# A change to a kernel

A Trainium2 kernel in raw Bass. Each change is traced through the code before it is run; then its result is given, and at the end why.

## The inputs

From the reference program:

~~~python
D_MODEL = 2048
BATCH = 1
SEQ = 256
DEPTH = 1
POOL_WIDTH = 1024
POOL_GROUPS = 4
POOL_WINDOWS = (2, 4, 8, 16)
POOL_GROUP_DIM = POOL_WIDTH // POOL_GROUPS
CONF_WIDTH = 1024
CONF_KERNEL = 31
SCONV_WIDTH = 1024
SCONV_KERNEL = 3
N_BRANCH = 3
OFF_POOL = POOL_WIDTH
OFF_CONF = OFF_POOL + 2 * CONF_WIDTH
OFF_SCONV = OFF_CONF + 3 * SCONV_WIDTH
D_IN = OFF_SCONV + N_BRANCH * D_MODEL
D_FF = 5504
FFN_KERNEL = 3
EPS = 1e-6
DEPTH_2 = 2
GRID_W = 64
CTX_LEN = 256
HD = 64
H_A = 8
D_A = H_A * HD
H_B = 12
HKV_B = 4
D_B = H_B * HD
KV_B = HKV_B * HD
H_C = 6
NOPE_C = 128
ROPE_DIM = 64
QK_C = NOPE_C + ROPE_DIM
V_C = 128
D_C = H_C * V_C
Q_LORA = 768
KV_LORA = 512
D_MIX = D_A + D_B + D_C
N_IN = 3 * D_A + D_B + 2 * KV_B + Q_LORA + KV_LORA + ROPE_DIM + D_MIX
NA_ROWS = 8
NA_COLS = 16
SW_WINDOW = 128
SW_BLOCK = 128
Q_BLOCK = 128
ROPE_BASE = 10000.0
ADA_SCALE = 0.5
NEG_INF = -1e30
_drawn_inputs = setup_inputs
def setup_inputs(seed=0):
    out = dict(first_inputs(seed))
    for name, value in second_inputs(seed + 1).items():
        if name != "x":
            out[name + "_2"] = value
    return out
def setup_inputs(seed=0):
    import zlib
    import numpy as np
    out = dict(_drawn_inputs(seed))
    spreads = {}
    factors = {'gate_b': 8.0,
     'pool_scale': 2.673,
     'conf_conv_b': 4.894,
     'conf_ln_g': 3.374,
     'conf_ln_b': 8.0,
     'ctx_2': 3.242,
     'norm_w_2': 8.0,
     'b_ada_2': 8.0,
     'qn_a_2': 8.0,
     'kn_a_2': 8.0,
     'rpb_a_2': 8.0,
     'qn_b_2': 8.0,
     'kn_b_2': 8.0,
     'sink_b_2': 8.0,
     'qa_norm_2': 8.0,
     'kva_norm_2': 8.0,
     'w_qb_2': 4.386,
     'qn_c_2': 8.0,
     'kn_c_2': 8.0}
    for name, (base, spread) in spreads.items():
        noise = np.random.default_rng([zlib.crc32(name.encode()), seed]).standard_normal(out[name].shape)
        drawn = base * np.exp(spread * noise) if base else spread * noise
        out[name] = __import__('jax').numpy.asarray(drawn.astype(out[name].dtype))
    for name, factor in factors.items():
        out[name] = (out[name] * factor).astype(out[name].dtype)
    return out
~~~

## The kernel

This version passes the check below. Parts that the changes do not touch are left out, as marked.

~~~python
from contextlib import ExitStack
import numpy as np
import concourse.bass as bass
from concourse import mybir
F32 = mybir.dt.float32
F32R = mybir.dt.float32r
ALU = mybir.AluOpType
ACT = mybir.ActivationFunctionType
AX_X = mybir.AxisListType.X
P = 128
D = 2048
S = 256
# ... lines 13 to 16 left out
QW = 8 * P
# ... lines 18 to 52 left out
def weave(quarters, mods, before=0, lags=(0, 1, 2)):
# ... lines 54 to 82 left out
ROW_WEAVE = {name: weave([2] * len(m), m) for name, m in ROW_MODS.items()}
# ... lines 84 to 147 left out
        elif name in ("z0", "z1"):
            l = int(name[1])
            own = {pos for e in Z_WEAVE[l] for pos, _ in e["pre"] + e["mods"]}
        elif name in ROW_WEAVE or name in ("c1", "out0"):
# ... lines 152 to 185 left out
def repeat(eng, count, body, peel=0):
# ... lines 187 to 198 left out
def build(nc, stream, xT, ctxT, params, consts, natten, out):
    c_dram = nc.dram_tensor("c_dram", (2, P * KD), F32, kind="Internal").ap()
    resid = nc.dram_tensor("resid_dram", (P, KD * 2 * S), F32, kind="Internal").ap()
    KIB = 1024
    at = {}
    top = [(nc.sbuf_base + 31) // 32 * 32]
    def region(name, size):
        at[name] = top[0]
# ... lines 207 to 226 left out
    X = sb("X", [KD, 2 * S], F32, "x")
# ... lines 228 to 231 left out
    qkv = sb("qkv", [12, 2 * S], F32, "q")
# ... lines 233 to 269 left out
    sq = sb("sq", [4, 2 * S], F32, "work", 0)
# ... lines 271 to 284 left out
    csq = sb("csq", [4, 2 * S], F32, "q", 12 * KIB)
# ... lines 286 to 292 left out
    with ExitStack() as ctx:
        psum = ctx.enter_context(nc.psum_tensor("psum", [P, 8, 512], F32))
        def sem(name):
            return ctx.enter_context(nc.semaphore(name))
# ... lines 297 to 300 left out
        psum_free = sem("psum_free")
# ... lines 302 to 313 left out
        h1_hi = sem("h1_hi")
        h1_lo = sem("h1_lo")
        gate_scaled = sem("gate_scaled")
        ctx_in = sem("ctx_in")
        vector_stage = sem("vector_stage")
# ... lines 319 to 324 stand in the diff
        cat_tmp = sem("cat_tmp")
        cat_hi = sem("cat_hi")
        cat_lo = sem("cat_lo")
        sig_ready = sem("sig_ready")
        sig_used = sem("sig_used")
# ... lines 330 to 396 left out
        jobs = []
        src_no = cat_no = pair_no = 0
        def job(name, srcs, n, width, scale=(), cat=(), after=None, roped=False, eps=EPS, at_=None, pairs=None):
            nonlocal src_no, cat_no, pair_no
            jobs.append(dict(name=name, srcs=srcs, n=n, width=width, scale=scale, cat=cat, after=after,
                             roped=roped, no=len(jobs), src0=src_no, cat0=cat_no, eps=eps, at=at_, pairs=pairs,
                             pair0=pair_no))
            src_no += len(srcs)
            cat_no += len(cat)
            pair_no += KD // 2 if pairs else 0
        def whole(ap):
            return (ap, ones, 0, P)
# ... lines 409 to 411 left out
        def split_no(j):
            return sum(jobs[i]["name"] in SPLIT for i in range(j))
        JOBS_OF = {}
        def group(name, fill):
            a = len(jobs)
            fill()
            JOBS_OF[name] = range(a, len(jobs))
        def rst_of(j, p0=0, p1=P):
            w = jobs[j]["width"]
            if jobs[j]["at"]:
                return jobs[j]["at"][1][p0:p1]
            return cq_rst[p0:p1, 0:w] if jobs[j]["name"] == "cq" else rst[p0:p1, j % 2, 0:w]
        def sum_of(j):
            if jobs[j]["at"]:
                c = jobs[j]["at"][0]
                return psum[:, 7, c:c + S]
            return psum[:, 4 + j % 2, 0:jobs[j]["width"]]
        def by_token(j):
            return jobs[j]["name"] == "hx1"
        hx1_factor = stat[:, 20:22]
        def running(name, acc, c, dst, pairs=None, eps=EPS):
            job(name, [whole(acc)], D, S, eps=eps, at_=(c, dst), pairs=pairs)
        group("norm1", lambda: job("norm1", [whole(X[:, k, 0:S]) for k in range(KD)], D, S))
        group("ln", lambda: job("ln", [whole(ln_sum[:, 1, :])], BR, S, at_=(0, rst[:, 1, 0:S])))
        group("norm2", lambda: running("norm2", racc[:, 0, 0:S], 0, rst[:, 0, 0:S]))
        group("hc0", lambda: running("hc0", racc[:, 0, S:2 * S], S, rst[:, 0, S:2 * S], (0, 1)))
        group("hx0", lambda: running("hx0", racc[:, 1, 0:S], 0, rst[:, 1, 0:S], (0, 0), EPS * EPS))
        group("final", lambda: running("final", racc[:, 1, S:2 * S], S, fin_rst[:, :]))
# ... lines 440 to 445 stand in the diff
                group("hc1", lambda: running("hc1", racc[:, 0, S:2 * S], S, fin_rst[:, :], (1, 1)))
            def heads(base, count, pname, width, roped):
                for k in range(count):
                    ap = qkv[:, base + k, 0:width]
                    job(pname, [(ap, halves, 0, P)], HD, width, scale=[(ap, pv(pname, l), 0, P)], roped=roped)
            def ga():
                heads(0, 4, "qn_a", chunks_w(l), False)
                heads(4, 4, "kn_a", 2 * S, False)
            group(f"a{l}", ga)
            def gb():
                heads(0, 6, "qn_b", chunks_w(l), True)
                heads(6, 2, "kn_b", 2 * S, True)
# ... lines 458 to 464 stand in the diff
            group(f"ckv{l}", lambda: lora("ckv", 6, 4, "kva_norm", ckvcat, 0))
            group(f"cq{l}", lambda: lora("cq", 0, 6, "qa_norm", hcat, 10))
        for l in range(LAYERS):
            layer_jobs(l)
        ropes, ROPES_OF = [], {}
        for l in range(LAYERS):
            for name, targets in ((f"b{l}", [qkv[:, k, 0:S] for k in range(8)]),
                                  (f"kpe{l}", [cqk[:, KR, 0:S]]),
# ... lines 473 to 476 left out
        for l in range(LAYERS):
            for name, src, base, count in ((f"a{l}", qkv, 8, 4), (f"b{l}", qkv, 8, 2), (f"c{l}", qkv, 0, 6)):
                VTS_OF[name] = range(len(vts), len(vts) + count)
                vts += [(src[:, base + k, :], k * P) for k in range(count)]
        def projections(name, l):
            w = chunks_w(l)
            tiles_, items = [], {}
            def at_(u, *item):
                items.setdefault(u, []).append(item)
            def heads_at(js, tile0):
                for n, j in enumerate(js):
                    t = tile0 + n
                    lag = 3 if l and name == "a" else 2
                    at_(t + lag, "sum", j, 0, 1)
                    at_(t + lag, "fin", j)
                    if jobs[j]["roped"]:
                        at_(t + 3, "rope", ROPES_OF[f"{name}{l}"][n])
                    at_(t + 1, "sq", j, 0, 1, t)
                    at_(t + 1, "sqlo", j)
            if name in "ab":
                nt = 12 if name == "a" else 10
                nq_, nv_ = (4, 4) if name == "a" else (6, 2)
                for t in range(nt):
                    at = ROW_WEAVE["a0"][t]["pos"] if name + str(l) == "a0" else 2 * t
                    tiles_.append((Q0[f"{name}{l}"] + at, 2, 8, hcat, 0, w if t < nq_ else 2 * S, qkv, t))
                heads_at(JOBS_OF[f"{name}{l}"], 0)
                for n, v in enumerate(VTS_OF[f"{name}{l}"]):
                    at_(nt - nv_ + n + 2, "vt", v, nt - nv_ + n)
            else:
                for t in range(11):
                    tiles_.append((Q0[f"c{l}"] + (C1_WEAVE if l else ROW_WEAVE["c0"])[t]["pos"], 2, 8, hcat, 0, 2 * S if t < 5 else w, qkv, t + 6 if t < 5 else t - 5))
                for t in range(12):
                    tiles_.append((Q0[f"kvb{l}"] + t, 1, 4, ckvcat, 0, 2 * S, cqk if t < 6 else qkv, KN + t if t < 6 else t - 6))
                for t in range(9):
# ... lines 511 to 525 stand in the diff
                for m in range(7):
                    at_(k0 + 3 + m, "cat", cq, m)
                n0 = CSQS * l
                at_(k0, "csq", n0)
                at_(k0 + 2, "col", n0)
                for h in range(H_C):
                    at_(k0 + 1 + h, "csq", n0 + 1 + h)
                    at_(k0 + 2 + h, "col", n0 + 1 + h)
                for g in range(3):
                    at_(k0 + 3 + 2 * g, "kfin", g)
                    at_(k0 + 4 + 2 * g, "spread", g)
                for n, v in enumerate(VTS_OF[f"c{l}"]):
                    at_(q0_ + n, "vt", v, v0 + n)
                for i in range(9):
                    at_(q0_ + i + 1, "csq", n0 + 7 + i)
                    at_(q0_ + i + 2, "col", n0 + 7 + i)
                    if i % 3 == 0:
# ... lines 543 to 549 stand in the diff
            return tiles_, [items.get(u, []) for u in range(steps)]
        CSQS = 16
        csqs = []
        for l in range(LAYERS):
            w_ = chunks_w(l)
            csqs.append(dict(l=l, src=qkv[:, 10, :], sel=halves[:, 0:1], col=24, width=2 * S, group=0, tile=4, psum=False))
            for h in range(H_C):
                csqs.append(dict(l=l, src=cqk[:, KN + h, :], sel=ones[:, 0:1], col=4 * (h % 2), width=2 * S, group=h // 2,
                                 tile=11 + h, psum=False))
            for i in range(9):
                t, m = i // 3, i % 3
                if m == 0:
                    csqs.append(dict(l=l, src=psum[:, BANK[T0[f"qb{l}"] + i], 0:w_], sel=halves[:, 0::HD],
                                     col=40, width=w_, group=3 + t, tile=23 + i, psum=True))
                else:
                    csqs.append(dict(l=l, src=cqk[:, 2 * t + m - 1, 0:w_], sel=ones[:, 0:1], col=32 + 4 * (m - 1), width=w_,
# ... lines 566 to 570 left out
        Y_PLACE = KD - Y_EARLY
        tiles_of_c = [projections("c", l)[0] for l in range(LAYERS)]
        def copied(first, t):
            return first + t + 1 + BANKS
        pairs, PAIRS_OF = [], {}
        biases = []
        def pair_of(l, kind, c, qt):
            q0 = P * qt
            ctx_q = qt >= 2
            k0, nk = (S, S) if ctx_q else (0, 2 * S)
            u = dict(no=len(pairs), kind=kind, c=c, nk=nk, k0=k0, q0=q0, bias=None, swa=None, sink=None,
                     scale=(QK_C if kind == "c" else HD) ** -0.5)
            halves_ = [slice(HD * a, HD * a + HD) for a in range(2)]
            if kind == "a":
                u.update(qk=[[(qkv[r, c, q0:q0 + P], qkv[r, 4 + c, k0:k0 + nk]) for r in halves_]], v=[P * c, P * c + HD],
# ... lines 586 to 589 left out
            elif kind == "b":
                t = c // 3
                u.update(qk=[[(qkv[r, c, q0:q0 + P], qkv[r, 6 + t, k0:k0 + nk]) for r in halves_]], v=[P * t, P * t + HD],
# ... lines 593 to 596 left out
            else:
                u.update(qk=[[(cqk[:, 2 * c + a, q0:q0 + P], cqk[:, KN + 2 * c + a, k0:k0 + nk]) for a in range(2)],
                             [(cqk[r, QROPE + c, q0:q0 + P], cqk[r, KR + c, k0:k0 + nk]) for r in halves_]],
# ... lines 600 to 611 left out
        def beside(kind, l):
            n, slots = len(PAIRS_OF[f"{kind}{l}"]), 4 * Z_SPLIT[l]["ab".index(kind) + 1]
            at = {2 + -(-p * (slots - 3) // (n + 1)): p for p in range(n + 2)}
            assert len(at) == n + 2 and max(at) < slots
            z0 = sum(Z_SPLIT[l][:"ab".index(kind) + 1])
            for s, p in at.items():
                assert p < 2 or pairs[PAIRS_OF[f"{kind}{l}"][p - 2]]["c"] + (0 if kind == "a" else 4) < z0 + (s - 2) // 4
            return at
        PIECE = {"pooled": 0, "sconv": 8, "acc": 16, "ffn": 32}
# ... lines 621 to 631 left out
        def _(sp):
# ... lines 633 to 654 left out
            def load(n0, i):
                for k in range(SLOTS):
                    n = n0 + SLOTS * i + k
                    sp.wait_ge(weights_used, n + 1)
                    src = stream[n] if isinstance(n, int) else \
                        stream[bass.ds(n, 1)].rearrange("a p c -> p (a c)")
                    sp.dma_start(raw[:, k, :], src).then_inc(raw_in[k], 16)
# ... lines 662 to 681 left out
        def _(act):
# ... lines 683 to 696 left out
            def squares(j, a, b):
                J = jobs[j]
                if J["name"] in SPLIT:
                    n, i = J["src0"], 2 * (split_no(j) % 2)
                    act.wait_ge(sq_used, n - (j > 0 and jobs[j - 1]["name"] in SPLIT))
                    act.activation(sq[:, i, 0:J["width"]], J["srcs"][0][0], ACT.Square)
                    act.drain()
                    act.activation(sq_hi[:, i + 1, 0:J["width"]], sq[:, i, 0:J["width"]], ACT.Copy).then_inc(sq_split, 1)
                    return
                for m in range(a, b):
                    ap, _, p0, p1 = J["srcs"][m]
                    n = J["src0"] + m
                    if n >= 4:
# ... lines 710 to 715 stand in the diff
                act.activation(r, r, ACT.Sqrt).then_inc(sqrt_ready, 1)
            def cat_hi_part(J, m):
                _, parts, cat, k = J["cat"][m]
                n = J["cat0"] + m
                act.wait_ge(cat_tmp, n + 1)
                for a, b, _, shift in parts:
                    if shift is None:
                        last = act.activation(cat[:, k, a:b], tmp[:, n % 2, a:b], ACT.Copy)
                    else:
                        last = act.activation(cat[:, k, a:b], tmp[:, n % 2, a:b], ACT.Identity, bias=shift)
                last.then_inc(cat_hi, 1)
            def run_job(j):
                J = jobs[j]
                if J["after"]:
                    act.wait_ge(vector_stage, STAGE[J["after"]])
                squares(j, 0, len(J["srcs"]))
                root(j)
                for m in range(len(J["cat"])):
                    cat_hi_part(J, m)
            def piece(n, nb, cat, k, c0):
                act.wait_ge(piece_ready, n + nb + 1)
                act.activation(pick(cat, k, c0, c0 + S), tmp[:, n % 2, 0:S], ACT.Copy).then_inc(piece_hi, 1)
            def of_tile(func, dst, bank, s, d, no, nb, bias=0.0, width=S, scale=1.0, c0=0, done=sig_ready):
                act.wait_ge(weights_used, s + d + SLOTS + 1)
                act.wait_ge(sig_used, no + nb + 1)
                act.activation(dst[:, no % 2, 0:width], psum[:, bank, c0:c0 + width], func, bias=bias,
                               scale=scale).then_inc(done, 1)
            def square(no, ring, d, srcs, scales):
                for m, (ap, scale) in enumerate(zip(srcs, scales)):
                    last = act.activation(rsq[:, ring, S * m:S * m + S], ap(), ACT.Square, scale=scale)
                last.then_inc(rsq_ready, 1)
            def pair(j, m):
                l, c = jobs[j]["pairs"]
                n = jobs[j]["pair0"] + m
# ... lines 750 to 794 left out
            for k in range(16):
                hi(C0["pool"] + k + AHEAD)
                if k % 2 == 1:
# ... lines 798 to 803 left out
                    act.drain().then_inc(psum_free, 1)
# ... lines 805 to 870 left out
            def y_hi(l, g):
# ... lines 872 to 875 left out
                at = (a + Y_PLACE) % KD
                act.activation(hcat[:, at:at + b - a, 0:chunks_w(l)], X[:, a:b, 0:chunks_w(l)], ACT.Copy).then_inc(ycat_hi, 1)
# ... lines 878 to 893 left out
            def ffn(weave_, c0, cb, n, g=0, at_=None, wide=None):
                for t, e in enumerate(weave_):
                    if wide is not None and 0 < t <= 2 * n:
                        ts = T0["ffn"] + 32 * wide + t - 1
                        act.wait_ge(weights_used, SQ[c0 + weave_[t - 1]["cpos"] + 1] + SLOTS + 1)
                        act.wait_ge(psum_free, BANKS + ts - 1)
# ... lines 900 to 907 left out
                    elif 0 < t <= 2 * n:
# ... lines 909 to 948 left out
            def projected(name, l):
                tiles_, items = projections(name, l)
                first = T0[f"{name}{l}"]
                for u, (s, nq) in enumerate(t[0:2] for t in tiles_):
                    hi(SQ.index(s) + AHEAD)
                    if name == "a" and l:
                        for m in [m for some in A1_PAIRS[u:u + 1] for m in some if m < KD // 2]:
                            pair(JOBS_OF["hc1"][0], m)
                    for_heads(items[u], first, l)
                    if nq == 2:
# ... lines 959 to 965 stand in the diff
                        n, C = it[1], csqs[it[1]]
                        if n == CSQS * l:
                            ckv = jobs[JOBS_OF[f"ckv{l}"][0]]
                            act.wait_ge(cat_lo, ckv["cat0"] + len(ckv["cat"]))
                        if C["psum"]:
                            act.wait_ge(weights_used, tiles_of_c[l][C["tile"]][0] + SLOTS + 1)
                        else:
                            act.wait_ge(psum_free, copied(first, C["tile"]))
                        if n >= 4:
                            act.wait_ge(csq_used, n - 3)
                        act.activation(csq[:, n % 4, 0:C["width"]], C["src"], ACT.Square).then_inc(csq_ready, 1)
                    elif it[0] in ("kfin", "qfin"):
                        col_root(l, it[1] + (3 if it[0] == "qfin" else 0))
                    elif it[0] == "vt":
# ... lines 980 to 982 left out
                                       psum[:, 7, :].rearrange("p (t c) -> p t c", t=4),
                                       ACT.Copy).then_inc(vt_used, 1)
                    elif it[0] == "cat" and it[2] < len(jobs[it[1]]["cat"]):
                        cat_hi_part(jobs[it[1]], it[2])
# ... lines 987 to 992 stand in the diff
                act.wait_ge(max_ready, no + 1)
                if no >= 2:
                    act.wait_ge(t_ready, no - 1)
                for h in range(2):
# ... lines 997 to 1012 left out
            def gate(l, z):
                name, t = Z_TILE[l][z]
                of_tile(ACT.Tanh, tmp, BANK[T0[name] + t], SQ[C0[name] + 2 * t + 1], 0, SIG[f"z{l}"] + z, 0,
                        width=chunks_w(l), scale=0.5)
            def z_beside(kind, l, carry):
                name, us = f"z{kind}{l}", PAIRS_OF[f"{kind}{l}"]
                at = beside(kind, l)
                z0 = sum(Z_SPLIT[l][:"ab".index(kind) + 1])
                n = Z_SPLIT[l]["ab".index(kind) + 1]
                for s in range(4 * n):
                    p = at[s] if s in at else len(us) + 1
# ... lines 1024 to 1034 left out
            for l in range(LAYERS):
# ... lines 1036 to 1052 left out
                for t, todo in enumerate(Z_CONV[l]):
                    for c in todo:
# ... lines 1055 to 1085 left out
        def _(vec):
# ... lines 1087 to 1103 left out
            def cat_lo_part(J, m):
                ap, parts, cat, k = J["cat"][m]
# ... lines 1106 to 1114 left out
            def deviation(j):
                J = jobs[j]
                r, s = (hx1_factor, psum[:, 6, 0:2]) if by_token(j) else (rst_of(j), sum_of(j))
                vec.wait_ge(sq_used, J["src0"] + len(J["srcs"]))
# ... lines 1119 to 1131 left out
            def cat_chunk(j, m):
                J = jobs[j]
                if m < len(J["cat"]):
                    ap, parts, cat, k = J["cat"][m]
# ... lines 1136 to 1173 left out
            vec.sem_inc(psum_free, BANKS)
# ... lines 1175 to 1192 left out
            def conf(i):
                for k in range(8):
# ... lines 1195 to 1206 left out
                    elif k % 4 == 1:
                        tile_done(s, d)
                        vec.tensor_tensor(half[:, 1, :], ps, rst_of(norm1), ALU.mult).then_inc(psum_free, 1)
                    else:
                        tile_done(s, d)
                        vec.tensor_tensor(half[:, 0, :], ps, rst_of(norm1), ALU.mult).then_inc(psum_free, 1)
# ... lines 1213 to 1239 left out
            for k in range(16):
                lo(C0["pool"] + k + AHEAD)
                if k % 2 == 1:
# ... lines 1243 to 1248 left out
                    shift, m, src = 1, 0, u
                    while shift < POOL_WINDOWS[t // 2]:
# ... lines 1251 to 1253 left out
                        shift, src = 2 * shift, upad[:, m, :]
# ... lines 1255 to 1262 left out
            def sconv(i):
                for k in range(24):
# ... lines 1265 to 1272 left out
                    if k % 6 == 3:
# ... lines 1274 to 1276 left out
                        vec.tensor_tensor(half[:, 0, :], psum[:, bank, 0:S], sig[:, no % 2, :],
                                          ALU.mult).then_inc(psum_free, 2)
# ... lines 1279 to 1285 left out
                    if k % 6 == 5:
# ... lines 1287 to 1289 left out
                        vec.tensor_tensor(tmp[:, n % 2, 0:S], psum[:, bank, 0:S], half[:, 1, :],
                                          ALU.mult).then_inc(psum_free, 1)
# ... lines 1292 to 1296 left out
            for k in range(2):
                lo(C0["mix"] + k + AHEAD)
                for m in range(4):
                    t = 4 * k + m
                    vec.wait_ge(mixed_hi, t + 1)
                    vec.scalar_tensor_tensor(hcat[:, KB + t, 3 * S:4 * S], psum[:, BANK[T0["mix"] + t], 0:S],
                                             pv("pool_scale", t), hcat[:, KB + t, S:2 * S].bitcast(F32), ALU.mult,
                                             ALU.subtract).then_inc(psum_free, 1)
            vec.drain().then_inc(mixed_lo, 1)
            def branch(name):
                def body(i):
                    for k in range(24):
                        s, d = Q0[name] + k, 24 * i
                        lo(C0[name] + k + AHEAD, d)
                        if k % 3 == 1:
                            t = k // 3
                            vec.wait_ge(right_ready, SIG[name] - SIG["br_c"] + t + 8 * i + 1)
                            vec.tensor_tensor(right[:, t % 2, :], psum[:, (T0[name] + 2 * t) % BANKS, 0:S],
                                              right[:, t % 2, :], ALU.add).then_inc(psum_free, 1)
                            vec.drain().then_inc(logit_ready, 1)
                        if k % 3 == 2:
                            t = k // 3
                            no = SIG[name] + t
                            acc = pick(X, 8 * i + t, S, 2 * S)
# ... lines 1321 to 1323 left out
                            vec.tensor_tensor(dst, psum[:, (T0[name] + 2 * t + 1) % BANKS, 0:S], sig[:, no % 2, :],
                                              ALU.mult).then_inc(psum_free, 1)
# ... lines 1326 to 1330 left out
                            else:
                                n = PIECE["acc"] + t
                                vec.wait_ge(piece_lo, n + 8 * i + 1)
                                vec.tensor_tensor(tmp[:, n % 2, 0:S], acc, dst, ALU.add).then_inc(piece_ready, 1)
# ... lines 1335 to 1376 left out
            def y_lo(l, g):
                a, b = YCAT[g]
                w, at = chunks_w(l), (a + Y_PLACE) % KD
                vec.wait_ge(ycat_hi, len(YCAT) * l + g + 1)
                vec.tensor_tensor(hcat[:, at:at + b - a, 2 * S:2 * S + w], X[:, a:b, 0:w],
                                  hcat[:, at:at + b - a, 0:w].bitcast(F32), ALU.subtract).then_inc(ycat_lo, 1)
# ... lines 1383 to 1420 left out
            def add_both(bank, j):
# ... lines 1422 to 1424 left out
                vec.tensor_tensor(xj, psum[:, bank, S:2 * S], xj, ALU.add).then_inc(psum_free, 1)
                vec.drain().then_inc(x_tile, 1)
            def add_up(bank, j):
                xj = pick(X, j, 0, S)
                vec.tensor_tensor(xj, psum[:, bank, 0:S], xj, ALU.add).then_inc(psum_free, 1)
# ... lines 1430 to 1432 left out
            def add_halves(bank, j):
# ... lines 1434 to 1436 left out
                vec.tensor_tensor(xj, psum[:, bank, S:2 * S], xj, ALU.add).then_inc(psum_free, 1)
# ... lines 1438 to 1477 left out
            def ffn(weave_, c0, q0, t0, cb, block0, n, g=0, at_=None, wide=None):
                for t, e in enumerate(weave_):
# ... lines 1480 to 1485 left out
                    if t < 2 * n:
# ... lines 1487 to 1489 left out
                        if wide is None:
                            vec.tensor_tensor(up[:, :], psum[:, (t0 + t) % BANKS, 0:S], rst_of(JOBS_OF["norm2"][0]),
                                              ALU.mult).then_inc(psum_free, 1)
                        else:
                            vec.wait_ge(up_right, 2 * FF_GROUP * (wide - 1) + t + 1)
                            vec.tensor_tensor(up[:, :], psum[:, (t0 + t) % BANKS, 0:S], tmp[:, t % 2, S:2 * S],
                                              ALU.add).then_inc(psum_free, 1)
# ... lines 1497 to 1568 left out
            def square_low(j):
                w, i = jobs[j]["width"], 2 * (split_no(j) % 2)
                vec.wait_ge(sq_split, split_no(j) + 1)
                vec.tensor_tensor(sq_hi[:, i, 0:w], sq[:, i, 0:w], sq_hi[:, i + 1, 0:w].bitcast(F32),
                                  ALU.subtract).then_inc(sq_ready, 1)
            def projected(name, l):
                tiles_, items = projections(name, l)
                for u, (s, nq) in enumerate(t[0:2] for t in tiles_):
# ... lines 1577 to 1596 left out
                    if name == "c" and u >= 23 and (u - 23) % 3 == 0:
                        vec.wait_ge(csq_ready, CSQS * l + 7 + u - 23 + 1)
                        vec.tensor_scalar(dst[:, j, 0:w], ps, pv("qn_cr", l), None, ALU.mult).then_inc(psum_free, 1)
                        vec.drain().then_inc(rope_in, 1)
                    else:
                        vec.tensor_copy(dst[:, j, 0:w], ps).then_inc(psum_free, 1)
# ... lines 1603 to 1684 left out
            def z_done(l, z):
# ... lines 1686 to 1688 left out
                vec.scalar_tensor_tensor(X[:, z, 0:w], tmp[:, no % 2, 0:w], 1.0, psum[:, BANK[T0[name] + t], 0:w], ALU.add,
                                         ALU.mult).then_inc(psum_free, 1)
                vec.drain().then_inc(sig_used, 1)
            def z_beside(kind, l, carry):
                name, us = f"z{kind}{l}", PAIRS_OF[f"{kind}{l}"]
                at = beside(kind, l)
# ... lines 1695 to 1721 left out
            for l in range(LAYERS):
# ... lines 1723 to 1768 left out
                def out_tile(l, j, bank, s, d):
# ... lines 1770 to 1780 left out
                    if l:
# ... lines 1782 to 1784 left out
                        vec.scalar_tensor_tensor(xj, psum[:, bank, S:2 * S], g, xj, ALU.mult, ALU.add).then_inc(psum_free, 1)
# ... lines 1786 to 1790 left out
                    last.then_inc(psum_free, 1)
                def row_products(e):
                    for pos, a in e["mods"]:
                        s, (j, n, half_) = Q0["out0"] + pos, OUT_ROWS[a]
                        vec.wait_ge(raw_in[s % SLOTS], 16 * (s // SLOTS + 1))
                        for c in range(n):
                            part = gate_half[:, c, a // 2:a // 2 + 1]
# ... lines 1798 to 1827 left out
        def _(pe):
            def weight(c, col, n=P):
                return whi[:, c % HI_SLOTS, col:col + n], wlo[:, SQ[c] % SLOTS, col:col + n]
            def tile(s, d, ts, td, cat, c0, loff, width, nq=2, nch=8, k0=0, ready=None, beside_=None, rows=(), rows_made=None, made=0):
                pe.wait_ge(psum_free, FREE[ts] + td)
# ... lines 1833 to 1850 left out
            def wide_tile(s, d, ts, td, c0, k0=0, ready=None):
                pe.wait_ge(psum_free, FREE[ts] + td)
# ... lines 1853 to 1864 left out
            def tiles(name, count, step, cat, c0, loff, width, skip=0, k0=0, wide=False):
# ... lines 1866 to 1871 left out
                if not skip:
                    repeat(pe, count // step, body)
                else:
                    body(0, skip)
                    with pe.Fori(1, count // step) as i:
# ... lines 1877 to 1895 left out
            def first_two(name, ready):
                s, t, width = C0[name], T0[name], S
                pe.wait_ge(psum_free, FREE[t + 1])
                def one(tile_, kk):
                    h, l_ = weight(s + 2 * tile_ + kk // 8, P * (kk % 8))
                    dst = psum[:, (t + tile_) % BANKS, 0:width]
                    pe.matmul(dst, h, hcat[:, kk, 0:width], start=(kk == 0), stop=False)
                    pe.matmul(dst, h, hcat[:, kk, 2 * S:2 * S + width], start=False, stop=False)
                    return pe.matmul(dst, l_, hcat[:, kk, 0:width], start=False, stop=(kk == KD - 1))
# ... lines 1905 to 1918 left out
            def pair_ready(j, kk):
                if kk % 2 == 0:
                    pe.wait_ge(h_lo, jobs[j]["pair0"] + kk // 2 + 3)
# ... lines 1922 to 1931 left out
            def sums(j, a, b):
                J = jobs[j]
                w = J["width"]
                dst = sum_of(j)
                if J["at"]:
                    pe.wait_ge(stat_ready, j)
                elif a == 0 and j >= 2:
                    pe.wait_ge(stat_ready, j - 1)
                if J["name"] in SPLIT:
                    i = 2 * (split_no(j) % 2)
                    pe.wait_ge(sq_ready, J["src0"] + 1)
                    pe.matmul(dst, halves_r[:, :], sq_hi[:, i + 1, 0:w], start=True, stop=False)
                    pe.matmul(dst, halves_r[:, :], sq_hi[:, i, 0:w], start=False, stop=True).then_inc(sq_used, 1)
                    return
                for m in range(a, b):
# ... lines 1947 to 1953 stand in the diff
                sums(j, 0, len(jobs[j]["srcs"]))
            def cat_ready(j):
                J = jobs[j]
                pe.wait_ge(cat_lo, J["cat0"] + len(J["cat"]))
            pe.sem_inc(weights_used, SLOTS)
            HC = (hcat, 0, 2 * S, S)
            pe.wait_ge(psum_free, 1)
# ... lines 1961 to 1980 left out
            for k in range(2):
                s = C0["mix"] + k
                pe.wait_ge(lo_ready, s + 1)
                for m in range(4):
                    t = 4 * k + m
                    pe.wait_ge(psum_free, FREE[T0["mix"] + t])
                    dst = psum[:, BANK[T0["mix"] + t], 0:S]
                    for c in range(2):
                        h, l_ = weight(s, P * (2 * m + c))
                        src = thirdcat[:, 2 * (t // 2) + c, :]
                        pe.matmul(dst, h, src[:, 0:S], start=(c == 0), stop=False)
                        pe.matmul(dst, h, src[:, S:2 * S], start=False, stop=False)
                        last = pe.matmul(dst, l_, src[:, 0:S], start=False, stop=(c == 1))
                last.then_inc(weights_used, 1)
            def branch(name, cat, c0, loff, k0):
                def body(i):
                    for t in range(8):
                        s, ts = C0[name] + 24 * i + 3 * t, T0[name] + 16 * i + 2 * t
                        wide_tile(s, 0, ts, 0, 0)
                        tile(s + 2, 0, ts + 1, 0, cat, c0, loff, S, nq=1, k0=k0)
# ... lines 2001 to 2004 left out
            def ln_at(t):
# ... lines 2006 to 2008 left out
                elif t == 7:
                    run_job(JOBS_OF["ln"][0])
            pe.wait_ge(piece_lo, PIECE["acc"] + 2)
# ... lines 2012 to 2016 left out
            wide_tile(C0["wo"], 0, T0["wo"], 0, S, ready=lambda q: pe.wait_ge(piece_lo, PIECE["acc"] + 8 * q + 8 + 2))
# ... lines 2018 to 2022 left out
            def down_tile(s, d, ts, td, nch):
                pe.wait_ge(psum_free, FREE[ts] + td)
# ... lines 2025 to 2028 left out
            def late(q0, d, t0, td, nch, ready, halved):
                for first in (True, False):
                    if not first:
                        ready()
                    for t in range(LATE):
                        if first:
                            pe.wait_ge(psum_free, t0 + t + td + 1)
# ... lines 2036 to 2080 left out
            def projected(name, l):
                tiles_, items = projections(name, l)
                first = T0[f"{name}{l}"]
                for u, (s, nq, nch, cat, k0, w) in enumerate(t[0:6] for t in tiles_):
# ... lines 2085 to 2088 left out
                    if name == "a" and l and u == 4:
                        ready = lambda q: pe.wait_ge(h_lo, jobs[JOBS_OF["hc1"][0]]["pair0"] + 4 * q + 4 + 2)
# ... lines 2091 to 2100 left out
            def for_heads(todo, first, l):
                for it in todo:
                    if it[0] == "sum":
                        sums(it[1], it[2], it[3])
                    elif it[0] == "col":
# ... lines 2106 to 2108 left out
                        if n == CSQS * l:
                            pe.wait_ge(stat_ready, JOBS_OF[f"cq{l}"][0] + 1)
# ... lines 2111 to 2117 left out
                    elif it[0] == "spread":
# ... lines 2119 to 2122 left out
                        else:
                            pe.wait_ge(rot_used, ROPES_OF[f"kpe{l}"][0] + 1)
# ... lines 2125 to 2138 left out
                    elif it[0] == "vt":
                        n, t = it[1], it[2]
                        pe.wait_ge(psum_free, copied(first, t))
# ... lines 2142 to 2186 left out
            def z_beside(kind, l, carry):
                name, us = f"z{kind}{l}", PAIRS_OF[f"{kind}{l}"]
                at = beside(kind, l)
# ... lines 2190 to 2201 left out
            def token_sums(j):
                J = jobs[j]
                pe.wait_ge(stat_ready, j)
                pe.wait_ge(sq_ready, J["src0"] + 1)
# ... lines 2206 to 2210 left out
                last.then_inc(sq_used, 1)
# ... lines 2212 to 2217 left out
            def last_out0(c, quarters=(0, 1), between=None):
                s, bank = C0["out0"] + OUT_WEAVE[-1]["cpos"], 5 if c else BANK[T0["out0"] + KD - 1]
                if not c:
                    pe.wait_ge(psum_free, FREE[T0["out0"] + KD - 1])
# ... lines 2222 to 2235 left out
            def out_chunks(l, t, a, b, rows=()):
                s, ts, w = C0[f"out{l}"] + 2 * t, T0[f"out{l}"] + t, chunks_w(l)
                dst = psum[:, BANK[ts], 0:w]
                if a == 0:
                    pe.wait_ge(psum_free, FREE[ts])
                for kk in range(a, b):
                    if kk in (a, 8):
                        pe.wait_ge(lo_ready, s + kk // 8 + 1)
                    if kk in [first for first, _ in YCAT]:
                        pe.wait_ge(ycat_lo, len(YCAT) * l + sum(first <= kk for first, _ in YCAT))
# ... lines 2246 to 2259 left out
            for l in range(LAYERS):
                w = chunks_w(l)
                e = Z_WEAVE[l][0]
                if l == 0:
                    pe.wait_ge(h_lo, jobs[JOBS_OF["hc0"][0]]["pair0"] + KD // 2 + 2)
                    pe.wait_ge(psum_free, T0["z0"] + 2)
# ... lines 2266 to 2286 left out
                pe.wait_ge(psum_free, BANKS + 1 + max(t for t in q_tiles if BANK[t] in (S_BANK, S_BANK + 1)))
# ... lines 2288 to 2318 left out
        def _(pool):
            def piece(n, nb, cat, k, c0, loff):
                pool.wait_ge(piece_hi, n + nb + 1)
                pool.tensor_tensor(pick(cat, k, c0 + loff, c0 + loff + S), tmp[:, n % 2, 0:S],
                                   pick(cat, k, c0, c0 + S).bitcast(F32), ALU.subtract).then_inc(piece_lo, 1)
# ... lines 2324 to 2362 left out
            def add_square(no, ring, d, acc):
                pool.wait_ge(rsq_ready, no + d + 1)
                pool.tensor_tensor(acc, acc, rsq[:, ring, 0:acc.shape[-1]], ALU.add)
# ... lines 2366 to 2370 left out
            pool.drain().then_inc(sq_ready, 1)
            for t in range(KD):
                piece(PIECE["acc"] + t, 0, hcat, t, S, 2 * S)
# ... lines 2374 to 2381 left out
            pool.drain().then_inc(sq_ready, 1)
# ... lines 2383 to 2388 left out
            pool.drain().then_inc(sq_ready, 1)
# ... lines 2390 to 2414 left out
            pool.drain().then_inc(sq_ready, 2)
# ... lines 2416 to 2424 left out
            def crow0_load(half_):
                src = c_dram[:, QW * half_:QW * half_ + QW].unsqueeze(0).to_broadcast([P, 2, QW])
                pool.dma_start(crow0[:, :, :], src).then_inc(crow0_in, 16)
            def square_low(j):
                w, i = jobs[j]["width"], 2 * (split_no(j) % 2)
# ... lines 2430 to 2435 stand in the diff
                pool.dma_start(r, X[:, :, 0:S]).then_inc(spilled, 16)
                if l == 0:
                    pool.wait_ge(c_stored, 16)
                    crow0_load(0)
                else:
                    pool.dma_start(crow1[:, :], c_dram[0].unsqueeze(0).to_broadcast([P, P * KD])).then_inc(crow1_in, 16)
                for j in JOBS_OF["a1"] if l else ():
                    square_low(j)
                pool.wait_ge(vt_used, VTS_OF[f"a{l}"][1] + 1)
                biases_in(f"a{l}")
                for j in JOBS_OF["b1"] if l else ():
                    square_low(j)
# ... lines 2448 to 2453 stand in the diff
                    pool.dma_start(crow[:, :], c_dram[0].unsqueeze(0).to_broadcast([P, P * KD])).then_inc(crow_in, 16)
                for a, b, done in ((0, 8, 4), (8, KD, len(YCAT))):
                    pool.wait_ge(ycat_lo, len(YCAT) * l + done)
                    pool.dma_start(X[:, a:b, 0:S], r[:, a:b, :]).then_inc(resid_in[a // 8], 16)
                    if l == 0:
                        pool.dma_start(X[:, a:b, S:2 * S], ctxT[:, a:b, :]).then_inc(resid_in[a // 8], 16)
                if l == 0:
# ... lines 2461 to 2464 left out
                    pool.drain().then_inc(sq_ready, 1)
                    add_square(RS["out0"] + KD, KD % 2, 0, racc[:, 0, S:2 * S])
                    pool.drain().then_inc(sq_ready, 1)
# ... lines 2468 to 2473 left out
def _stream(w):
# ... lines 2475 to 2508 left out
    for l in range(LAYERS):
        u = w["w_in_2"][l]
        qa, ka, va, qb, kb, vb, cq, ckv, kpe, z = np.split(
            u, [512, 1024, 1536, 2304, 2560, 2816, 3584, 4096, 4160], axis=1)
        zq = _quarters(np.concatenate([z[:, :512], _heads(z[:, 512:1280], 1), z[:, 1280:]], axis=1))
        na, nb = Z_SPLIT[l][0], sum(Z_SPLIT[l][:2])
# ... lines 2515 to 2519 left out
        cw = _quarters(np.concatenate([ckv, kpe, kpe, cq], axis=1))
# ... lines 2521 to 2527 left out
        put(_quarters(np.concatenate([part for t in range(0, H_C, 2) for part in (
# ... lines 2529 to 2616 left out
~~~

## The check

Each version is built for the chip and then run in the instruction-level simulator with its race detector on. The run must end, and the outputs must be finite and agree with the reference within bounds. A version can fail by a data race, a semaphore race, a deadlock, NaN or inf, wrong values, a read of memory that it has not written, or a refusal by the build. The simulator fills memory that was never written with NaN and refuses most reads of bytes that still belong to an earlier tile. The race detector takes semaphore waits and drains, with what follows from them, as order. Queue order serves between TensorE's matmuls and transposes, except in the row-tile case below; on another engine it does not order a compute instruction's write after an earlier compute instruction's read, whatever the distance. It also counts as data races, when nothing orders them, two engines on one PSUM bank and 32-partition quadrant, reads included; two matmuls from different row tiles of one tiling mode into one bank and quadrant; and two Pool instructions in which different Q7 cores both read or both write the same 16 partitions, the cores being counted from each operand's start partition. A wait on an engine's compute instruction covers its earlier compute instructions. Most reads of SBUF or PSUM bytes last written under another tensor's name are refused, padding included.

## Change 1, to the kernel above

~~~diff
--- before.py
+++ after.py
@@ -319,6 +319,8 @@
         sq_ready = sem("sq_ready")
         sq_used = sem("sq_used")
         sq_split = sem("sq_split")
+        part_ready = sem("part_ready")
+        part_used = sem("part_used")
         halves_in = sem("halves_in")
         stat_ready = sem("stat_ready")
         sqrt_ready = sem("sqrt_ready")
@@ -440,6 +442,9 @@
         def chunks_w(l):
             return 2 * S if l == 0 else S
         QROPE, KN, KR = 6, 9, 15
+        LORA_SUMS = {"ckv": (3,), "cq": (2, 3)}
+        LORA_ADDS = {"ckv": (0, 3), "cq": (3, 4)}
+        LORA_BASE = {"ckv": 6, "cq": 0}
         def layer_jobs(l):
             if l:
                 group("hx1", lambda: running("hx1", racc[:, 0, 0:S], 0, psum[:, 7, 0:S], (1, 0)))
@@ -458,7 +463,7 @@
             group(f"b{l}", gb)
             def lora(name, base, count, pname, cat, first):
                 w = chunks_w(l) if name == "cq" else 2 * S
-                srcs = [whole(qkv[:, base + k, 0:w]) for k in range(count)]
+                srcs = [whole(sq[:, n, 0:w]) for n in LORA_SUMS[name]]
                 pieces = [(qkv[:, base + k, 0:w], [(0, w, pv(pname, count * l + k), None)], cat, first + k)
                           for k in range(count)]
                 job(name, srcs, P * count, w, cat=pieces)
@@ -511,15 +516,16 @@
                     tiles_.append((Q0[f"qb{l}"] + t, 1, 6, hcat, 10, w, cqk, QROPE + t // 3 if t % 3 == 0 else 2 * (t // 3) + t % 3 - 1))
                 k0, v0, q0_ = 11, 17, 23
                 ckv, cq = JOBS_OF[f"ckv{l}"][0], JOBS_OF[f"cq{l}"][0]
-                at_(4, "sq", ckv, 0, 4, 3)
-                at_(5, "sum", ckv, 0, 4)
+                for m in range(4):
+                    at_(m + 1, "part", ckv, m, l, m)
+                at_(5, "sum", ckv, 0, 1)
                 at_(5, "fin", ckv)
                 for m in range(5):
                     at_(6 + m, "cat", ckv, m)
-                at_(9, "sq", cq, 0, 3, 7)
-                at_(10, "sum", cq, 0, 3)
-                at_(k0, "sq", cq, 3, 6, 10)
-                at_(k0 + 1, "sum", cq, 3, 6)
+                for m in range(6):
+                    at_(6 + m, "part", cq, m, l, 5 + m)
+                at_(k0, "sum", cq, 0, 1)
+                at_(k0 + 1, "sum", cq, 1, 2)
                 at_(k0 + 1, "fin", cq)
                 at_(k0 + 1, "kpe")
                 at_(k0 + 2, "rope", ROPES_OF[f"kpe{l}"][0])
@@ -543,7 +549,7 @@
                         at_(q0_ + i + 2, "rope", ROPES_OF[f"qc{l}"][i // 3])
                     if i % 3 == 2:
                         at_(q0_ + i + 2, "qfin", i // 3)
-            order = ("sum", "kpe", "fin", "rope", "vt", "cat", "col", "kfin", "spread", "qfin", "sq", "csq", "sqlo")
+            order = ("sum", "kpe", "fin", "rope", "vt", "cat", "col", "kfin", "spread", "qfin", "sq", "part", "csq", "sqlo")
             for u in items:
                 items[u].sort(key=lambda it: order.index(it[0]))
             steps = max(len(tiles_), max(items) + 1)
@@ -710,6 +716,21 @@
                         after = J["src0"] if j and jobs[j - 1]["name"] in SPLIT else 0
                         act.wait_ge(sq_used, max(n - 3, after))
                     act.activation(sq[p0:p1, n % 4, 0:J["width"]], ap, ACT.Square).then_inc(sq_ready, 1)
+            def lora_square(j, m, l):
+                J = jobs[j]
+                a0, adds = LORA_ADDS[J["name"]]
+                src = qkv[:, LORA_BASE[J["name"]] + m, 0:J["width"]]
+                if m == 0:
+                    act.activation(J["srcs"][0][0], src, ACT.Square).then_inc(part_ready, 1)
+                elif m <= adds:
+                    a = 7 * l + a0 + m - 1
+                    if a >= 2:
+                        act.wait_ge(part_used, a - 1)
+                    act.activation(sq[:, a % 2, 0:J["width"]], src, ACT.Square).then_inc(part_ready, 1)
+                else:
+                    act.wait_ge(part_used, 7 * l + a0 + adds)
+                    act.wait_ge(sq_used, J["src0"] + 1)
+                    act.activation(J["srcs"][1][0], src, ACT.Square).then_inc(sq_ready, 1)
             def root(j):
                 act.wait_ge(stat_ready, j + 1)
                 r = hx1_factor if by_token(j) else rst_of(j)
@@ -959,7 +980,7 @@
                         hi(SQ.index(s) + 1 + AHEAD)
                 return items[len(tiles_):]
             def for_heads(todo, first, l):
-                for it in sorted(todo, key=lambda it: it[0] not in ("sq", "csq")):
+                for it in sorted(todo, key=lambda it: it[0] not in ("sq", "part", "csq")):
                     if it[0] == "fin":
                         root(it[1])
                     elif it[0] == "csq":
@@ -987,6 +1008,9 @@
                     elif it[0] == "sq":
                         act.wait_ge(psum_free, copied(first, it[4]))
                         squares(it[1], it[2], it[3])
+                    elif it[0] == "part":
+                        act.wait_ge(psum_free, copied(first, it[4]))
+                        lora_square(it[1], it[2], l)
             def probabilities(no):
                 u = pairs[no]
                 b, nk = 2 * (no % 2), u["nk"]
@@ -1947,7 +1971,7 @@
                     _, sel, p0, p1 = J["srcs"][m]
                     n = J["src0"] + m
                     pe.wait_ge(sq_ready, n + 1)
-                    src = J["srcs"][m][0] if J["at"] else sq[p0:p1, n % 4, 0:w]
+                    src = J["srcs"][m][0] if J["at"] or J["name"] in LORA_SUMS else sq[p0:p1, n % 4, 0:w]
                     pe.matmul(dst, sel[p0:p1], src, start=(m == 0),
                               stop=(m == len(J["srcs"]) - 1)).then_inc(sq_used, 1)
             def run_job(j):
@@ -2430,6 +2454,15 @@
                 pool.wait_ge(sq_split, split_no(j) + 1)
                 pool.tensor_tensor(sq_hi[:, i, 0:w], sq[:, i, 0:w], sq_hi[:, i + 1, 0:w].bitcast(F32),
                                    ALU.subtract).then_inc(sq_ready, 1)
+            def lora_adds(l, name, j):
+                a0, adds = LORA_ADDS[name]
+                acc, w = jobs[j]["srcs"][0][0], jobs[j]["width"]
+                for m in range(1, adds + 1):
+                    a = 7 * l + a0 + m - 1
+                    pool.wait_ge(part_ready, 9 * l + (0 if name == "ckv" else 4) + m + 1)
+                    pool.tensor_tensor(acc, acc, sq[:, a % 2, 0:w], ALU.add)
+                    pool.drain().then_inc(part_used, 1)
+                pool.drain().then_inc(sq_ready, 1)
             for l in range(LAYERS):
                 r = resid.rearrange("p (k t) -> p k t", k=KD)[:, :, 0:S]
                 pool.wait_ge(vector_stage, STAGE["out0" if l else "x_ffn"])
@@ -2448,6 +2481,9 @@
                 if l == 0:
                     pool.wait_ge(gate0_mods, ROW_CHUNKS)
                     crow0_load(1)
+                for name in ("ckv", "cq"):
+                    lora_adds(l, name, JOBS_OF[f"{name}{l}"][0])
+                if l == 0:
                     pool.wait_ge(gate0_mods, 2 * ROW_CHUNKS)
                     pool.dma_start(crow_ctx[:, :], c_dram[1].unsqueeze(0).to_broadcast([P, P * KD])).then_inc(crow_in, 16)
                     pool.wait_ge(vt_used, VTS_OF["c0"][-1] + 1)
~~~

### Trace

1. The hunks, in order:
 - Two semaphores, `part_ready` and `part_used`.
 - Tables: `LORA_SUMS` (`sq` slots 3; 2 and 3), `LORA_ADDS` ((0,3); (3,4)), `LORA_BASE` (6; 0).
 - `lora` sources become `sq` slots, so ckv has 1 source instead of 4 and cq 2 instead of 6.
 - Items: "part" replaces "sq" for ckv at steps 1 to 4 and for cq at steps 6 to 11. The sums are now at 5, 11 and 12.
 - `order` gains "part".
 - ScalarE gets `lora_square`; the `for_heads` sort key and a dispatch branch change.
 - TensorE `sums` reads `J["srcs"][m][0]` for lora jobs.
 - GpSimd gets `lora_adds`, called after `crow0_load(1)`; the `if l == 0` block is split around it.

2. Indices of the parts. The tiles t = 0..4 go to `qkv` t+6, so ckv part m reads `qkv` 6+m from tile m. It waits `copied(first, m)` at step m+1. The cq tiles t = 5..10 go to `qkv` t-5, so part m reads `qkv` m from tile 5+m, at step 6+m. The tuple is ("part", j, m, l, tile), so `it[4]` is the tile. These agree with the base arguments of `lora` (6 and 0).

3. Counts on `part_ready`. Each layer gives 4 increments from ckv (m = 0..3) and 5 from cq (m = 0..4); cq m = 5 takes the last branch and raises `sq_ready` instead. That makes 9 per layer. GpSimd waits `9 * l + (0 or 4) + m + 1`: ckv m = 1 waits 2, which covers the seed m = 0 too; m = 3 waits 4; cq m = 1 waits 6; cq m = 4 waits 9. Layer 1 starts at 11. Every threshold names its own increment, and only ScalarE raises this semaphore.

4. Slots 0 and 1. In layer 0 ckv uses a = 0, 1, 2 (slots 0, 1, 0) and cq a = 3..6 (slots 1, 0, 1, 0). Layer 1 starts at a = 7, slot 1, whose previous holder among the parts is a = 5. The wait `part_used >= a - 1` means that adds 0..a-2 are done: a = 2 waits 1, a = 7 waits 6. Increments are 3+4 = 7 per layer, each on a drain after its add, so the read of the slot has completed. Reuse closes here.

5. Does the seed `act.activation(J["srcs"][0][0], src, ACT.Square)` overwrite slot 3 while TensorE still reads the last b job? A split job reads `sq_hi[:, i+1]` and `sq_hi[:, i]`, and the seed itself has no `sq_used` wait. The order arrives otherwise: VectorE's `deviation` waits `sq_used` for the whole job, and `root(j)` on ScalarE then waits `stat_ready, j + 1`. ScalarE executes the root of the last b job before the c projection, so all reads of slots 0 to 3 by the b sums precede it. The same chain covers a = 0 and 1, which do not wait, and the cq seed in slot 2.

6. Accumulator on GpSimd. `pool.tensor_tensor(acc, acc, sq[:, a % 2, 0:w], ALU.add)` is followed by a drain. The Trainium skill's GPSIMD page warns that consecutive Pool instructions are no barrier between cores; here every operand starts at partition 0, each core meets only its own 16 partitions, and the drain stands between. Operands are fp32 in SBUF, with no PSUM, so the instruction is legal. Width is 512, or 256 for cq in layer 1, in seed, parts and sum alike.

7. `sq_ready` now has GpSimd and ScalarE as producers. For ckv with source number n, TensorE waits n+1, raised by the final GpSimd drain. Earlier increments, VectorE's `square_low` in layer 0 among them, precede it through sum, deviation, `root` and `part_ready`. For cq, GpSimd raises src0+1 and ScalarE's m = 5 raises src0+2. Could ScalarE's come first? The `part_used` wait alone would not stop it, since `part_used` rises before the last drain. The next line, `act.wait_ge(sq_used, J["src0"] + 1)`, does: TensorE raises that only after seeing src0+1. The same wait covers the ckv sum's read of slot 3. GpSimd's next increment in the out0 phase follows its wait on the last c0 `vt_used`, issued by ScalarE after m = 5. No swap remains.

8. Can the m = 5 wait stall? At step 11 ScalarE waits for TensorE's `sum` of source 0, also at step 11. That needs the add of m = 4, whose square ScalarE made at step 10. TensorE's tile 11 needs ckvcat pieces of steps 6 to 10 and weights that ScalarE's `hi` makes before `for_heads`. The TensorE order between tile and items is left out, but neither order needs ScalarE's later work. ScalarE puts part before csq within the step, and csq waits only on ckv `cat_lo`, already under way. Then sum 1 and fin run at step 12. No cycle appears.

9. GpSimd's queue is the other stall risk. In layer 0 the adds sit behind `gate0_mods >= ROW_CHUNKS` and before `2 * ROW_CHUNKS`. `ROW_WEAVE` is used for a0 and c0, and `crow0_load` handles half 0 and half 1. The definition of `ROW_MODS` is left out. The second wait now comes after the adds and cannot hold them. Its load into `crow_ctx` is merely later. In layer 1 the adds follow the b1 `square_low` calls and precede the `ycat_lo` waits, in the order in which the data arrive.

10. TensorE reads `sq[:, 3]` for ckv and `sq[:, 2]`, `sq[:, 3]` for cq, with `start` at m = 0 and `stop` at m = 1. The group stays open over steps 11 to 12, shorter than the former 10 to 12, in the same bank 4 + j % 2. The sums of 4 and of 5+1 squares match P * count.

11. Later overwrites. `csq` lies 12 KiB into the q region, which is `qkv` 6 to 9, and ScalarE writes it at step 11. ScalarE's own queue would not order that after the part reads, but the `cat_lo` wait does, through `part_ready`, the adds, the sum and the cat pieces. VectorE's kvb copies into `qkv` 0 to 5 start at tile 17, after cq deviation, which follows the m = 5 square. In layer 1 the first a job waits `sq_used` for all earlier sources, because hc1 before it is not a split job; its slot 0 was released by the `part_used` wait of m = 5.

12. Is slot 3 free of other tensors of the "work" region at step 1 rather than 4? Those allocations are left out. Head squares of b at step 1 use the same buffer right after an attention phase, which speaks for it without proving it.

13. Forecast: every printed wait matches its producer. The riskiest new access is the unguarded seed into slot 3, closed by `act.wait_ge(stat_ready, j + 1)` in `root` of the last b job; the second is the mixed `sq_ready`, closed by the `sq_used` wait. What remains is the unprinted placement of the `gate0_mods` rows. A pass is expected.

Verdict before the run: it passes the check (chance of passing: 79 in 100).

### Result

The version passed the check. It also gave the right result on a Trainium2 chip.

## Why change 1 passed

A near version failed with a semaphore race:

~~~text
SemaphoreRace: Activation (I-4429) increments semaphore 132:sq_ready from 39 to 40 and is not ordered after PE (I-27756)'s wait for it >= 39, which can be met by Pool (I-34463) (incremented it to 39) and also by this update: on hardware the wait may pass after either.
~~~

From that version to this one:

~~~diff
--- before.py
+++ after.py
@@ -730,5 +730,5 @@
                 else:
                     act.wait_ge(part_used, 7 * l + a0 + adds)
-                    act.wait_ge(sq_used, J["src0"])
+                    act.wait_ge(sq_used, J["src0"] + 1)
                     act.activation(J["srcs"][1][0], src, ACT.Square).then_inc(sq_ready, 1)
             def root(j):
~~~

The place most likely to break is the cq source pair. GpSimd's last drain raises `sq_ready` for source 0 and ScalarE's `act.activation(J["srcs"][1][0], src, ACT.Square).then_inc(sq_ready, 1)` raises it for source 1.

Counting sources with KD = 16: norm1 gives 16, five single jobs make 21, a0 and b0 add 8 each, so ckv has `src0` 37 and cq of layer 0 has 38. TensorE waits 39 for cq source 0, the wait in the message.

The near version waited only `sq_used >= 38`, already met once the ckv sum was done. `part_used` gave no more help: GpSimd raises it before the separate drain that raises `sq_ready`. ScalarE's increment (I-4429) was therefore unordered with Pool's (I-34463), and PE's wait for 39 (I-27756) could be met by either.

With `act.wait_ge(sq_used, J["src0"] + 1)` ScalarE waits for 39, which TensorE's source-0 matmul raises only after its own wait for 39 has passed. ScalarE's increment is thus ordered behind that wait. The rule, that an increment which a wait does not count but by which it can also be met must be ordered after that wait or after the increments that it counts, fits the message. What the near version would do on a chip: not run.

The trace in hindsight. The forecast was right. Step 7 decided it: it saw that `part_used` "rises before the last drain" and closed the gap with the `sq_used` wait, exactly the line by which the near version differs. Step 13 ranked this second, behind the slot 3 seed.

Step 8 is false in "csq waits only on ckv `cat_lo`": the first csq also waits `act.wait_ge(psum_free, copied(first, C["tile"]))` with tile 4, and in layer 1, where n = 16, `csq_used` at 13. Neither makes a cycle.

Steps 8, 9 and 12 leaned on left-out lines: TensorE's order within a step, the placement of the `gate0_mods` rows, and the allocations sharing "work". The passing run settles these as no deadlock and no reported overlap in the simulator; the chip run gave the right result.

To carry over. When two engines come to raise one semaphore for successive sources, check that the later increment waits for proof that the earlier increment has been made or that the consumer has passed its wait on it. A wait on the earlier producer's other semaphore is not that proof if it rises first.
